# A change to a kernel

A Trainium2 kernel in raw Bass. Each change is traced through the code before it is run; then its result is given, and at the end why.

## The inputs

From the reference program:

~~~python
D_MODEL = 2048
BATCH = 1
SEQ = 256
DEPTH = 1
GLA_HEADS = 4
GLA_DK = D_MODEL // 16
GLA_DV = D_MODEL // 8
GLA_GATE_RANK = 16
GLA_GATE_TAU = 16.0
GLA_CHUNK = 64
CONV_WIDTH = 4
NSA_HEADS = 8
NSA_KV_HEADS = 2
NSA_GROUP = NSA_HEADS // NSA_KV_HEADS
NSA_HEAD_DIM = 128
CMP_BLOCK = 32
CMP_STRIDE = 16
CMP_HIDDEN = 128
SEL_BLOCK = 64
SEL_TOPK = 16
WINDOW = 512
Q_BLOCK = 128
D_FF = -(-8 * D_MODEL // (3 * 256)) * 256
EPS = 1e-6
NEG = -1e30
GLA_QK = GLA_HEADS * GLA_DK
GLA_VW = GLA_HEADS * GLA_DV
GLA_QKV = 2 * GLA_QK + GLA_VW
NSA_QW = NSA_HEADS * NSA_HEAD_DIM
NSA_KVW = NSA_KV_HEADS * NSA_HEAD_DIM
MIX_WIDTH = GLA_VW + NSA_QW
PROJ_SIZES = (GLA_QKV, GLA_GATE_RANK, GLA_VW, NSA_QW, NSA_KVW, NSA_KVW, NSA_KVW, NSA_KVW, NSA_KVW, NSA_KVW, 3 * NSA_HEADS)
PROJ_WIDTH = sum(PROJ_SIZES)
DEPTH_2 = 2
GRID_W = 64
CTX_LEN = 256
HEAD_DIM = 128
HALF_DIM = HEAD_DIM // 2
AXIS_FREQS = HEAD_DIM // 4
ROPE_THETA = 10000.0
N_HEADS_A = 8
N_KV_A = 2
N_HEADS_B = 8
N_KV_B = 2
def setup_inputs(seed=0):
    out = dict(first_inputs(seed))
    for name, value in second_inputs(seed + 1).items():
        if name != "x":
            out[name + "_2"] = value
    return out
def setup_inputs(seed=0):
    import zlib
    import numpy as np
    out = dict(_drawn_inputs(seed))
    spreads = {}
    factors = {'attn_norm_g': 4.352,
     'gla_gate_w2': 3.897,
     'gla_gate_b': 64.0,
     'gla_norm_g': 6.178,
     'nsa_q_norm_g': 8.0,
     'nsa_kc_norm_g': 46.251,
     'nsa_ks_norm_g': 8.0,
     'nsa_kw_norm_g': 8.0,
     'cmp_k_pos': 8.0,
     'ffn_norm_g': 10.877,
     'ev_pre_g_2': 3.793,
     'ev_post_g_2': 200.0,
     'ev_q_norm_2': 28.233,
     'ev_k_norm_2': 25.368,
     'ev_sink_2': 8.0,
     'od_mod_b_2': 9.674,
     'od_pre_g_2': 142.291,
     'od_post_g_2': 200.0,
     'cmp_v_pos': 8.0,
     'ev_mod_b_2': 4.012,
     'od_pool_scale_2': 22.47}
    for name, (base, spread) in spreads.items():
        noise = np.random.default_rng([zlib.crc32(name.encode()), seed]).standard_normal(out[name].shape)
        drawn = base * np.exp(spread * noise) if base else spread * noise
        out[name] = __import__('jax').numpy.asarray(drawn.astype(out[name].dtype))
    for name, factor in factors.items():
        out[name] = (out[name] * factor).astype(out[name].dtype)
    return out
~~~

## The kernel

This version passes the check below. Parts that the changes do not touch are left out, as marked.

~~~python
from contextlib import ExitStack
import numpy as np
import concourse.bass as bass
from concourse import mybir
F32 = mybir.dt.float32
F32R = mybir.dt.float32r
ACT = mybir.ActivationFunctionType
ALU = mybir.AluOpType
AX = mybir.AxisListType
P = 128
T = 256
TT = T // P
# ... lines 13 to 22 left out
FFN_TILES = 5632 // P
CHUNKS = (16, 16, 12)
assert sum(CHUNKS) == FFN_TILES
# ... lines 26 to 29 left out
STAGES = [("last", 1), ("conv", 16), ("gout", 8), ("nkv", 12), ("nq", 8), ("outg", 8), ("outn", 8),
          ("up0", 32), ("down0", 16), ("up1", 32), ("down1", 16), ("up2", 12), ("up2b", 12), ("down2", 16),
          ("ev_kv", 8), ("ev_q", 8), ("ev_q2", 8), ("ev_z", 16), ("ev_out", 16),
          ("od_u", 16), ("od_z", 16), ("pool", 4), ("od_out", 16)]
FIRST, COUNT = {}, {}
_s = 0
for _n, _c in STAGES:
    FIRST[_n], COUNT[_n] = _s, _c
# ... lines 38 to 47 left out
STORED = {n: FIRST[n] for n in FIRST}
STORED["pool"], STORED["od_z"] = FIRST["od_z"], FIRST["od_z"] + COUNT["pool"]
CMP_HALVES = 4
MOD_TILES = 96
MOD_GROUPS = {"up0": 0, "down0": 1, "up1": 2, "down1": 3, "up2": 4, "up2b": 5,
              "ev_kv": 6, "ev_q": 7, "ev_q2": 8, "ev_z": 9, "ev_out": 10, "od_z": 11}
SECOND = ("up0", "up1")
MOD_STAGES = list(MOD_GROUPS)
assert len(MOD_STAGES) == MOD_TILES // 8
def products(stage, k):
    if stage not in MOD_GROUPS:
        return ()
    n = COUNT[stage]
# ... lines 61 to 67 stand in the diff
    return sum(COUNT[n] for n in JOINT[:JOINT.index(stage)]) + k + 1
BOTH = (0, 1, 2, 3)
MOD_BANK = {"ev_kv": 4, "ev_q": 6, "ev_q2": 6, "ev_out": 7}
def mod_vecs(stage):
    return 2 if MOD_GROUPS[stage] in BOTH else 1
def mod_sums(stage, c):
    return sum(mod_vecs(n) for n in MOD_STAGES[:MOD_STAGES.index(stage)]) + c + 1
SUMS_OF = {"down0": "up0", "up1": "down0", "down1": "up1", "up2": "down1", "up2b": "up2", "down2": "up2b",
           "ev_q": "ev_kv", "ev_q2": "ev_q", "ev_z": "ev_q2", "ev_out": "ev_z"}
SUMS_STEP = {"ev_q2": 1, "ev_z": 1}
# ... lines 78 to 111 left out
def steps(eng, stage, body, first=0, last=0, splits=(), between=None):
    n = COUNT[stage]
# ... lines 114 to 163 left out
def half_width(i, s, c):
    short = c == 1 and FIRST["down2"] <= s < FIRST["down2"] + COUNT["down2"]
    return (CHUNKS[2] - 8) * P if short and isinstance(i, int) else HALF
def build(nc, x, ctx_in, w_main, w_side, cols_in, cons_in, gla_masks_in, counts_in, gate_w2_in, cmp_w2_in, out):
    stack = ExitStack()
    with stack:
        K = 1024
        sems = {}
        def S(name):
            if name not in sems:
                sems[name] = stack.enter_context(nc.semaphore(name))
            return sems[name]
# ... lines 176 to 178 left out
        RAW, HI, LO, SIDE, RES, B, A, PR, CO = (0, 16 * K, 32 * K, 48 * K, 64 * K, 80 * K, 112 * K, 144 * K, 189 * K)
# ... lines 180 to 187 left out
        b_act, a_act = ba_act[:, 0, :, :, :], ba_act[:, 1, :, :, :]
        a_hi, a_lo = a_act[:, :, 0, :], a_act[:, :, 1, :]
        b_hi, b_lo = b_act[:, :, 0, :], b_act[:, :, 1, :]
# ... lines 191 to 201 left out
        gate_w2 = small("gate_w2", [P, 512])
        cmp_w2 = small("cmp_w2", [P, 2, P])
# ... lines 204 to 226 left out
        od_rs = small("od_rs", [P, T])
# ... lines 228 to 273 left out
        c_den = at("c_den", n_small + 2208, [P, TT, 2])
        c_p = at("c_p", n_small + 2240, [P, 2, TT, 2, N_CMP])
        f_sum = at("f_sum", PR + 38 * K, [P, 2, T])
        f_sq = at("f_sq", PR + 41 * K, [P, 2, 2, T])
        up_x = at("up_x", PR + 36 * K, [P, 2, T])
        sg = at("sg", PR + 40 * K, [P, 1, T])
        gated = at("gated", PR + 41 * K, [P, 2, T])
        sq_tile = at("sq_tile", PR + 43 * K, [P, 2, T])
        sq_sum = at("sq_sum", PR + 40 * K, [P, T])
        low_b = at("low_b", PR + 36 * K, [P, 2, T])
        sum_b = at("sum_b", PR + 38 * K, [P, 2, T])
        e_ksq = at("e_ksq", PR + 16 * K, [P, 4, T])
        e_krs = at("e_krs", PR + 20 * K, [P, 4, T])
        e_krot = at("e_krot", PR + 24 * K, [P, 2, 2, T])
        e_qsq = at("e_qsq", A + 24 * K, [P, 2, 2, T])
        e_rot = at("e_rot", A + 28 * K, [P, 2, 2, T])
        e_prob = at("e_prob", PR + 32 * K, [P, 2, TT, 2, T])
        e_prob_t = at("e_prob_t", A + 16 * K, [P, 2, 4, TT, P])
        od_act = at("od_act", A, [P, 16, 2, T + 2], F32R)
        u_t = at("u_t", PR + K // 2, [P, 16, T])
        f_a = at("f_a", PR + 16 * K + K // 2, [P, 4, T + 8])
        f_b = at("f_b", PR + 21 * K, [P, 4, T + 8])
        pooled = at("pooled", PR + 26 * K, [P, 16, T])
        z_act = at("z_act", PR + 26 * K, [P, 16, T])
        ps = stack.enter_context(nc.psum_tensor("ps", [P, 8, 512], F32))
# ... lines 299 to 315 left out
        halves_used = S("halves_used")
# ... lines 317 to 320 left out
        silu_ready = S("silu_ready")
# ... lines 322 to 330 left out
        def _(sp):
# ... lines 332 to 342 left out
            sp.dma_start(gate_w2[0:16, :], gate_w2_in).then_inc(S("small_in"), 16)
            sp.dma_start(cmp_w2[:, :, :], cmp_w2_in).then_inc(S("small_in"), 16)
# ... lines 345 to 348 left out
            def loads(stage):
                s0, s1 = max(FIRST[stage], 2), FIRST[stage] + COUNT[stage]
                stored = 2 * (STORED[stage] - FIRST[stage])
# ... lines 352 to 360 left out
            for stage, count in STAGES:
                if FIRST[stage] < FIRST_LAYER:
                    continue
                loads(stage)
                if stage == "down0":
                    sp.wait_ge(dve_read, dve_reads("down0"))
# ... lines 367 to 375 left out
        def _(pool):
            def side_load(i, n, free):
                if free is not None:
                    pool.wait_ge(*free)
# ... lines 380 to 426 left out
            def loads_and_low(stage):
                m0 = group_start(stage) + 2
                for k in range(16):
                    side_load(0, m0 + k + 2 * CMP_HALVES, (mods_added, m0 + k - 1))
                    pool.wait_ge(S("low_out"), low_outs(stage, k))
# ... lines 432 to 435 left out
            mod_loads(2, group_start("down0") + 2)
            loads_and_low("down0")
            mod_loads(group_start("up1") + 2, group_start("down1") + 2)
            loads_and_low("down1")
            mod_loads(group_start("up2") + 2, group_start("ev_kv") + 2)
            for k in range(16):
                add_square(1, k)
            mod_loads(group_start("ev_kv") + 2, group_start("ev_out") + 2)
            mods_and_squares(group_start("ev_out") + 2, 2)
# ... lines 445 to 448 left out
        def _(pe):
# ... lines 450 to 470 left out
            def step(stage, i, k, act, kt=16, free=None, split=None):
                width = T + 2 if stage in ("od_u", "od_z") else T
                s = FIRST[stage] + k
                par = s % 2
                if free is not None:
                    pe.wait_ge(*free)
                for c in range(2):
                    if s == 1 and c == 1:
                        pe.wait_ge(S("x_diag"), 1)
                        pe.wait_ge(S("x_fd"), 3)
                        pe.matmul(ps[:, 2, 0:T], ones, x_diag[:, :, :], start=True, stop=True).then_inc(S("x_rb"), 1)
                    pe.wait_ge(lo_ready, i * 4 + (2 * s + c + 1))
                    nb = min(8, kt - 8 * c)
                    waits = split[0] if split else None
                    if stage in JOINT:
                        mm = joint_products(par, c, par, act, c == 0, c == 1, waits)
                    else:
                        mm = half_products(ps[:, par, 0:width], c, par, range(nb), *act, 8 * c, c == 0, c == 1, waits)
                    mm.then_inc(halves_used, 1)
            def half(stage, k, c, act, cols, kts, first, last, split=None):
                slot, bank = 2 * ((FIRST[stage] + k) % 2) + c, (FIRST[stage] + k) % 2
# ... lines 492 to 500 left out
            def context_first(chain):
                s, base = FIRST["ev_kv"], dve_reads("ev_kv")
# ... lines 503 to 510 left out
                for c in range(2):
                    for k in range(2):
                        mm = half("ev_kv", k, c, b_act, x_cols, range(8), c == 0, c == 1, ("norm_lo", normed("ev", -1)))
                        if (c, k) == (1, 1):
                            mm.then_inc(halves_used, 2)
                        elif k == 0:
                            mm.then_inc(halves_used, 1)
                for k in range(2):
                    next(chain)
            def both_inputs(k, chain):
                s, bank = FIRST["ev_kv"] + k, (FIRST["ev_kv"] + k) % 2
                pe.wait_ge(dve_read, dve_reads("ev_kv") + k - 1)
                for c in range(2):
# ... lines 524 to 531 left out
                    mm.then_inc(halves_used, 1)
# ... lines 533 to 548 left out
            def run(stage, act, kt=16, split=None, summed=None, chain=None, before=None, sums=True, start=0):
                base = dve_reads(stage)
                def body(i, k):
# ... lines 552 to 555 left out
                    step(stage, i, k, act, kt, None if base + k < 2 else (dve_read, i * 2 + (base + k - 1 if k >= 2 * start else base)),
# ... lines 557 to 563 left out
                        if 0 <= c < mod_vecs(SUMS_OF[stage]):
                            sum_mods(SUMS_OF[stage], c)
                steps(pe, stage, body,
                      first=COUNT[stage] if chain is not None else 2 if split or stage in SUMS_OF else 0)
                if summed is not None and sums:
                    norm_sums(summed)
            def run_z(stage, done, act, chain=None, reads=None):
                def body(i, k):
# ... lines 572 to 580 stand in the diff
                        next(chain)
                    if stage in SUMS_OF and k == SUMS_STEP.get(stage, 0):
                        sum_mods(SUMS_OF[stage], 0)
                steps(pe, stage, body, first=COUNT[stage] if chain is not None else 2 if reads is not None else 0)
            def turn(src_ap, bank, at_col, rows=P, ncols=P, base=0):
                return pe.transpose(ps[0:ncols, bank, at_col:at_col + rows], src_ap, ident[base:base + rows, base:base + rows])
            def sum_mods(stage, c):
                g = MOD_STAGES.index(stage)
# ... lines 589 to 607 left out
            def l1_chain():
# ... lines 609 to 638 left out
                for t in range(FIRST_LAYER):
                    if t == 2:
                        pe.wait_ge(S("small_in"), 64)
                        pe.wait_ge(dve_read, 1)
                        for h in range(4):
                            mm = pe.matmul(ps[:, 2 + h // 2, (h % 2) * T:(h % 2 + 1) * T], gate_w2[0:16, h * P:(h + 1) * P],
# ... lines 645 to 709 left out
                    if t == 36:
                        pe.wait_ge(S("n_hs"), 1)
                        pe.wait_ge(S("g_yr"), 3)
                        pe.matmul(ps[:, 7, T:T + 2 * N_CMP], cmp_w2[:, 0, :], hid[:, 0:2 * N_CMP], start=True, stop=True)\
                          .then_inc(S("n_kc"), 1)
                        for kv in range(2):
                            mm = pe.matmul(ps[0:N_CMP, 4, kv * P:(kv + 1) * P],
                                           hid[:, (2 + kv) * N_CMP:(3 + kv) * N_CMP], cmp_w2[:, 1, :], start=True, stop=True)
# ... lines 718 to 795 left out
            def run_out(stage, tile0):
                for k in range(COUNT[stage]):
                    s = FIRST[stage] + k
                    pe.wait_ge(dve_read, s - 1)
                    for c in range(2):
                        pe.wait_ge(lo_ready, 2 * s + c + 1)
                        half_products(ps[:, s % 2, c * T:(c + 1) * T], c, s % 2, range(8), b_hi, b_lo, tile0, True, True)\
                            .then_inc(halves_used, 1)
                    next(chain)
            chain = l1_chain()
            run("last", (a_hi, a_lo), split=[("x_lo", 0)], chain=chain)
            run("conv", (a_hi, a_lo), chain=chain)
            for stage in ("gout", "nkv"):
                run(stage, a_act, chain=chain)
            run("nq", (a_hi, a_lo), chain=chain)
# ... lines 811 to 826 left out
            for c, n in enumerate(CHUNKS):
# ... lines 828 to 830 left out
                if c == len(CHUNKS) - 1:
                    run("up2b", a_act)
                last = c == len(CHUNKS) - 1
                run(f"down{c}", (b_hi, b_lo) if last else b_act, kt=n, split=[("gate_lo", silus)],
                    chain=ctx_chain() if last else None)
            def ev_chain():
                kv_read, q_read = dve_reads("ev_kv"), dve_reads("ev_q")
# ... lines 838 to 897 left out
                        for tt in range(TT):
                            for n in range(4):
                                mm = turn(e_prob[:, h % 2, tt, n // 2, (n % 2) * P:(n % 2 + 1) * P], 4 + tt, n * P)
                        mm.then_inc(S("ea_t"), 1)
                    yield
            chain = ev_chain()
            pe.wait_ge(S("ctx_lo"), 8)
            context_first(chain)
            for k in range(2, COUNT["ev_kv"]):
# ... lines 907 to 913 stand in the diff
                    for tt in range(TT):
                        mm = turn(res[:, f, tt * P:(tt + 1) * P], 3 + (f // 2) % 4, tt * T + (f % 2) * P)
                    if f % 2:
                        mm.then_inc(S("res_t"), 1)
            def od_first(chain):
                s = FIRST["od_u"]
                sum_mods("ev_out", 0)
                pe.wait_ge(S("ev_res"), 1)
                turn_res(0)
                for q in range(4):
                    c = q // 2
                    for k in range(2):
# ... lines 926 to 935 left out
                        if (q, k) == (3, 1):
                            mm.then_inc(halves_used, 2)
                        elif q % 2 and k == 0:
                            mm.then_inc(halves_used, 1)
# ... lines 940 to 958 left out
            run_z("od_z", 16, od_pair, reads=dve_reads("od_z") - 2)
            base = dve_reads("pool")
            for g in range(4):
                s = FIRST["pool"] + g
# ... lines 963 to 966 left out
                for c in range(2):
                    pe.wait_ge(lo_ready, 2 * s + c + 1)
                    for n in range(2):
                        mm = half_products(ps[:, bank + c, n * T:(n + 1) * T], c, par, range(4 * n, 4 * n + 4),
                                           b_hi, b_lo, 4 * g, True, True)
                    mm.then_inc(halves_used, 1)
                if g == 0:
                    sum_mods("od_z", 0)
            pe.wait_ge(silu_ready, FFN_TILES + 33)
# ... lines 976 to 988 left out
            run("od_out", b_act, split=[("gate_lo", FFN_TILES + 16)], summed="od_post", chain=out_chain(), sums=False)
# ... lines 990 to 999 left out
        def gate_silu_steps(act, stage, silus, root):
            def extra(i, k):
                s = FIRST[stage] + k
                if s == FIRST["up0"] and isinstance(i, int):
                    root("ffn", rstd[:, :])
                    act.activation(warm[:, :], ident[:, 0:2], ACT.Silu).then_inc(silu_ready, 1)
                act.wait_ge(S("gate_y"), i + (silus + k // 2 + 1))
                if k % 2 == 0:
# ... lines 1008 to 1020 stand in the diff
            def hi(i, s, halves=(0, 1)):
                for c in halves:
                    slot = 2 * (s % 2) + c
                    act.wait_ge(raw_full[slot], i * 16 + 16 * (s // 2 + 1))
                    if s >= 2:
                        act.wait_ge(halves_used, i * 4 + (2 * s + c - 3))
                    n = half_width(i, s, c)
                    act.activation(w_hi[:, slot, 0:n], raw[:, slot, 0:n], ACT.Copy).then_inc(hi_ready, 1)
            def low_half(stage, i, k, dst):
                s = FIRST[stage] + k
                act.wait_ge(halves_used, i * 4 + (2 * s + 2))
# ... lines 1032 to 1037 left out
                if stage in ("up1", "up2") and isinstance(i, int) and k < 2:
                    act.wait_ge(S("low_added"), 16 * ("up1", "up2").index(stage) + 15 + k)
                act.activation(dst(k), ps[:, s % 2, T:2 * T], ACT.Copy).then_inc(S("low_out"), 1)
            def ahead(stage, first=0, extra=None, squared=None, of=None, chain=None, gate=None, low=None, rounded=1):
                base = dve_reads(stage)
                def square(i, k):
                    act.wait_ge(dve_read, i * 2 + (base + k + 1))
                    if stage in SUM_LAST:
                        act.activation(pr[:, k, :], sum_b[:, k % 2, :], ACT.Copy, scale=gate[:, k:k + 1])
                        src = sum_b[:, k % 2:k % 2 + 1, :]
                    elif of is None:
                        src = ps[:, (FIRST[stage] + k) % 2:(FIRST[stage] + k) % 2 + 1, 0:T]
                    else:
                        src = of[:, k:k + 1, :] if isinstance(i, int) else of[:, bass.ds(i * 2 + k, 1), :]
                    if not isinstance(i, int) or k >= 2:
                        act.wait_ge(S("squares_added"), i * 2 + (square_at(squared) + k - 1))
                    act.activation(sq_tile[:, k % 2:k % 2 + 1, :], src, ACT.Square).then_inc(S("squared"), 1)
                def body(i, k):
                    if FIRST[stage] + k + 1 < STEPS and (not isinstance(i, int) or k + 1 >= rounded):
                        hi(i, FIRST[stage] + k + 1)
                    if chain is not None:
                        next(chain)
                    if extra is not None:
                        extra(i, k)
                    if stage in SUM_LAST and k:
                        square(i, k - 1)
                    if low is not None:
                        low_half(stage, i, k, low)
                    if squared is not None and stage not in SUM_LAST and k:
                        square(i, k - 1)
                if squared is not None:
                    first = 4
                if chain is not None or stage in SUM_LAST:
                    first = COUNT[stage]
                steps(act, stage, body, first=first)
                if squared is not None:
                    square(0, COUNT[stage] - 1)
# ... lines 1075 to 1080 left out
            def shift_hi(name, y, dst, shift):
                for f in range(16):
                    act.wait_ge(S("norm_y"), scaled(name, f))
                    if shift is None:
                        ins = act.activation(dst[:, f, :], y[:, f, :], ACT.Copy)
# ... lines 1086 to 1088 left out
            def x_rounded(q):
                for f in range(4 * q, 4 * q + 4):
                    act.wait_ge(S("x_fd"), f // 2 + 1)
                    act.activation(a_hi[:, f, :], res[:, f, :], ACT.Copy, scale=col("attn_g", f)).then_inc(S("x_hi"), 1)
# ... lines 1093 to 1108 left out
            def l1_chain():
                for t in range(FIRST_LAYER):
                    if t == 0:
# ... lines 1112 to 1115 left out
                        act.activation(csil[:, :, :], col("cvec", 0, 32).rearrange("p (t c) -> p t c", c=2), ACT.Silu)\
                           .then_inc(S("csil"), 1)
                    h = nsa_head(t, 4)
                    if h is not None:
                        act.wait_ge(S("at_pv"), h + 1)
                        act.activation(b_hi[:, 8 + h, :], ps[:, 7, 0:T], ACT.Copy).then_inc(S("mix_hi"), 1)
# ... lines 1122 to 1139 left out
                    if t == 9:
                        act.wait_ge(dve_read, 9)
                        act.activation(pr[:, 0:8, :], pr[:, 0:8, :], ACT.Silu).then_inc(S("g_silu"), 1)
# ... lines 1143 to 1148 left out
                    if t == 13:
                        act.wait_ge(S("g_kt"), 1)
                        act.activation(k_tok[:, :, :], ps[:, 2:4, :], ACT.Copy).then_inc(S("g_ktok"), 1)
                    if t == 17:
                        act.wait_ge(dve_read, 17)
                        act.activation(pr[:, 8:16, :], pr[:, 8:16, :], ACT.Silu).then_inc(S("g_silu"), 1)
                    if t == 18:
                        act.wait_ge(S("g_vt"), 1)
                        for tt in range(TT):
                            bank = (2, 6)[tt]
                            act.activation(v_tok[:, tt, :], ps[:, bank:bank + 2, :].rearrange("p a n -> p (a n)"), ACT.Copy)\
# ... lines 1160 to 1165 left out
                    if t == 27:
                        act.wait_ge(dve_read, 25)
                        act.activation(pr[:, GOUT:GOUT + 8, :], pr[:, GOUT:GOUT + 8, :], ACT.Silu).then_inc(S("g_silu"), 1)
# ... lines 1169 to 1171 left out
                    if 33 <= t < 37:
                        h = t - 33
                        act.wait_ge(S("g_yr"), h + 1)
                        act.activation(b_hi[:, 2 * h:2 * h + 2, :], g_y[:, h % 2, :, :], ACT.Copy).then_inc(S("g_hi"), 1)
# ... lines 1176 to 1178 left out
                    if t == 36:
                        act.wait_ge(cmp_used, 2 * CMP_HALVES)
                        act.activation(hid[:, :].rearrange("p (a b) -> p a b", a=2),
                                       ps[:, 7, 0:64].rearrange("p (a b) -> p a b", a=2)[:, :, 0:2 * N_CMP], ACT.Silu)\
# ... lines 1183 to 1188 left out
                    if t == 38:
                        act.wait_ge(S("n_vt"), 1)
                        act.activation(v_nsa[:, :, :, :], ps[:, 2:4, :].rearrange("p a (f n) -> p a f n", f=4), ACT.Copy)\
# ... lines 1192 to 1213 left out
                    if h is not None:
# ... lines 1215 to 1218 left out
                        act.activation(pt_first[:, b, :, 0:P], ps[:, 4, 0:T].rearrange("p (a n) -> p a n", a=2), ACT.Copy)
                        act.activation(pt_cmp[:, b, :], ps[0:N_CMP, 4, T:2 * T], ACT.Copy)
                        act.activation(pt_first[:, b, :, P:T], ps[:, 5, 0:T].rearrange("p (a n) -> p a n", a=2), ACT.Copy)
                        act.activation(pt_second[:, b, :, :], ps[:, 5, T:2 * T].rearrange("p (a n) -> p a n", a=2), ACT.Copy)\
# ... lines 1223 to 1235 left out
                    if t > FIRST["outn"]:
                        ffn_tiles(t - FIRST["outn"] - 1)
                    yield
            def ffn_tiles(k):
                act.wait_ge(dve_read, dve_reads("outn") + k + 1)
                for f in (2 * k, 2 * k + 1):
                    act.activation(a_hi[:, f, :], res[:, f, :], ACT.Copy, scale=col("ffn_g", f)).then_inc(S("norm_hi"), 1)
# ... lines 1243 to 1246 left out
            for stage in ("last", "conv"):
                ahead(stage, chain=chain)
            ahead("gout", chain=chain, low=lambda k: pr[:, GOUT + k, :])
            ahead("nkv", chain=chain, low=lambda k: pr[:, NKC + k, :])
            for stage in ("nq", "outg", "outn"):
                ahead(stage, chain=chain)
            ffn_tiles(7)
            def ctx_chain():
                for t in range(16):
# ... lines 1256 to 1264 left out
                    if 0 <= g < 8:
                        act.wait_ge(S("ctx_y"), g + 1)
                        act.activation(a_hi[:, 2 * g:2 * g + 2, :], ctx_y[:, g % 2, :, :], ACT.Copy)\
                           .then_inc(S("ctx_hi"), 1)
                    yield
            for c, n in enumerate(CHUNKS):
                ahead(f"up{c}", extra=gate_silu_steps(act, f"up{c}", sum(CHUNKS[:c]), root), first=2,
                      low=lambda k: up_x[:, k % 2, :])
                if c == len(CHUNKS) - 1:
                    ahead("up2b", extra=gate_silu_steps(act, "up2b", sum(CHUNKS[:c]) + 6, root),
                          low=lambda k: up_x[:, k % 2, :])
                if c < len(CHUNKS) - 1:
                    ahead(f"down{c}", first=2, low=lambda k: up_x[:, k % 2, :])
                else:
                    ahead(f"down{c}", squared="ev", of=res, chain=ctx_chain())
            hi(0, FIRST["ev_kv"] + 1)
            root("ev", rstd[:, :])
            shift_hi("ev", sq, b_hi, lambda f: mods[:, f, 0:1])
            def ev_chain():
                kv_read, q_read = dve_reads("ev_kv"), dve_reads("ev_q")
                for t in range(SLOTS):
# ... lines 1286 to 1293 left out
                    if t in (5, 9):
                        g = t // 8
                        act.wait_ge(S("e_vt"), g + 1)
                        for src in range(2):
                            t0 = 8 * src + 4 * g + 2
                            act.activation(pr[:, t0:t0 + 2, :], ps[:, 6 + src, :].rearrange("p (f t) -> p f t", f=2),
                                           ACT.Copy).then_inc(S("e_vtok"), 1)
# ... lines 1301 to 1313 left out
                    if h is not None:
# ... lines 1315 to 1317 left out
                        for tt in range(TT):
                            act.activation(e_prob_t[:, h % 2, :, tt, :], ps[:, 4 + tt, :].rearrange("p (a n) -> p a n", a=4),
                                           ACT.Copy).then_inc(S("ea_pt"), 1)
                    h = head_at(t, 4)
                    if h is not None:
                        act.wait_ge(S("ea_pv"), h + 1)
                        act.activation(pr[:, 16 + h, :], ps[:, 7, 0:T], ACT.Copy).then_inc(S("ea_out"), 1)
# ... lines 1325 to 1332 left out
                                           ACT.Exp, bias=at_nb[:, b + tt:b + tt + 1],
                                           scale=q_rs[:, tt, h:h + 1] if h < 8 else SCALE,
                                           accum_out=at_den[:, b + tt:b + tt + 1]).then_inc(S("ea_exp"), 1)
                        if h >= 8:
                            act.activation(at_sink[:, b:b + 2], at_nb[:, b:b + 2], ACT.Exp,
                                           bias=col("sink", h - 8)).then_inc(S("ea_se"), 1)
                    yield
            chain = ev_chain()
# ... lines 1341 to 1347 stand in the diff
                        act.activation(warm[:, :], ident[:, 0:2], ACT.Sqrt)
                    if t == 15:
                        hi(0, FIRST["od_u"] + 1, (0,))
                    yield
            ahead("ev_out", squared="ev_post", gate=ev_gate, chain=ev_out_chain(), low=lambda k: low_b[:, k % 2, :])
            hi(0, FIRST["od_u"] + 1, (1,))
            root_of_sums("ev_post", ps[:, 2, 0:T], rstd[:, :])
            for q in range(4):
                act.wait_ge(S("ev_res"), q + 1)
                for f in range(4 * q, 4 * q + 4):
                    act.activation(od_act[:, f, 0, 2:T + 2], res[:, f, :], ACT.Copy, scale=od_gain[:, f:f + 1])\
                       .then_inc(S("norm_hi"), 1)
                act.activation(sq2[:, 4 * q:4 * q + 4, :], res[:, 4 * q:4 * q + 4, :], ACT.Square).then_inc(S("od_sq"), 1)
            hi(0, FIRST["od_u"] + 2, (0,))
            root_of_sums("od", ps[:, 2, 0:T], od_rs[:, :])
            hi(0, FIRST["od_u"] + 2, (1,))
            hi(0, FIRST["od_u"] + 3)
            def pool_chain():
                for t in range(32):
                    if t in (3, 5, 6, 8):
                        q = (3, 5, 6, 8).index(t)
                        for g in (2 * q, 2 * q + 1):
                            act.wait_ge(S("res_t"), g + 1)
                            act.activation(res_tok[:, g, :, :], ps[:, 3 + g % 4, :].rearrange("p (a t) -> p a t", a=TT),
                                           ACT.Copy).then_inc(S("res_tok"), 1)
                    if t in POOL_DONE:
                        g = POOL_DONE.index(t)
                        act.wait_ge(S("pool_y"), g + 1)
                        act.activation(b_hi[:, 4 * g:4 * g + 4, :], pooled[:, 4 * g:4 * g + 4, :], ACT.Copy)\
                           .then_inc(S("pool_hi"), 1)
                    yield
            def u_shift(i, k):
                if k:
                    act.wait_ge(dve_read, dve_reads("od_u") + k)
                    act.activation(u_t[:, k - 1, :], u_t[:, k - 1, :], ACT.Identity, bias=od_shift[:, k - 1:k])\
# ... lines 1383 to 1389 stand in the diff
            ahead("od_u", extra=u_shift, chain=chain, rounded=4)
            u_shift(0, COUNT["od_u"])
            act.activation(warm[:, :], ident[:, 0:2], ACT.Silu)
            ahead("od_z", extra=z_silu, chain=chain)
            z_silu(0, COUNT["od_z"])
            for g in range(4):
                hi(0, FIRST["pool"] + g + 1)
                for n in range(0, 4, 2):
                    act.wait_ge(S("od_y"), 4 * g + n + 2)
                    act.activation(b_hi[:, 4 * g + n:4 * g + n + 2, :], pr[:, 4 * g + n:4 * g + n + 2, :], ACT.Copy)\
                       .then_inc(S("od_hi"), 1)
            def out_chain():
                for t in range(16):
                    g = t // 2 - 2
                    if t % 2 == 0 and g in KEPT:
                        act.wait_ge(S("y_t"), 2 * g + 2)
                        act.activation(y_tok[:, g, :, :], ps[:, turned_bank(g), :].rearrange("p (a t) -> p a t", a=TT),
                                       ACT.Copy).then_inc(S("y_tok"), 1)
# ... lines 1408 to 1410 left out
            ahead("od_out", squared="od_post", gate=od_gate, chain=out_chain(), low=lambda k: low_b[:, k % 2, :])
            root_of_sums("od_post", ps[:, 2, 0:TT], o_rs[:, :])
        @block.vector
        def _(dve):
# ... lines 1415 to 1451 left out
            def reading(stage, read, first=0, chain=None, after=None, rounded=1):
                def body(i, k):
                    s = FIRST[stage] + k
                    if stage == "ev_q":
                        next(chain)
                    if s + 1 < STEPS and (not isinstance(i, int) or k + 1 >= rounded):
                        lo(i, s + 1)
                    if stage in ("ev_kv", "ev_q2", "ev_z"):
                        next(chain)
                    if stage in SUMS_OF and isinstance(i, int):
                        c = k - SUMS_STEP.get(stage, 0) - 1
                        if 0 <= c < mod_vecs(SUMS_OF[stage]):
                            read_mods(SUMS_OF[stage], c)
                    if chain is not None:
                        next(chain)
                    if isinstance(i, int) or k < DT:
                        for m in products(stage, k):
                            add_mod(stage, i, m)
                    if read is not None:
                        dve.wait_ge(halves_used, i * 4 + (2 * s + 2))
                        read(i, k, s % 2)
                grouped = stage in MOD_GROUPS
                if grouped:
                    first = COUNT[stage] if COUNT[stage] != DT else max(first, 3)
                steps(dve, stage, body, first=COUNT[stage] if chain is not None else first)
                if after is not None:
                    after()
            def tile(t, i, k):
                return t[:, k:k + 1, :] if isinstance(i, int) else t[:, bass.ds(i * 2 + k, 1), :]
            def psum_tile(bank):
                return ps[:, bank:bank + 1, 0:T]
# ... lines 1483 to 1515 left out
            def x_rest(g):
                for f in range(2 * g, 2 * g + 2):
                    dve.wait_ge(S("x_hi"), f + 1)
                    dve.scalar_tensor_tensor(out=a_lo[:, f, :], in0=res[:, f, :], scalar=col("attn_g", f),
                                             in1=a_hi[:, f, :].bitcast(F32), op0=ALU.mult, op1=ALU.subtract)\
# ... lines 1521 to 1566 left out
            def sum_read(stage, t0):
                def read(i, k, bank):
                    dve.wait_ge(S("low_out"), low_outs(stage, k))
                    y = pr[:, t0 + k:t0 + k + 1, :]
                    dve.tensor_tensor(y, psum_tile(bank), y, ALU.add).then_inc(dve_read, 1)
                return read
            def gated_read(gate):
                def read(i, k, bank):
                    g = gate[:, k:k + 1] if isinstance(i, int) else gate[:, bass.ds(i * 2 + k, 1)]
                    dve.tensor_scalar(tile(pr, i, k), psum_tile(bank), g, None, ALU.mult).then_inc(dve_read, 1)
                return read
            def both_read(stage, name):
                def read(i, k, bank):
                    dve.wait_ge(S("low_out"), low_outs(stage, k))
                    if k >= 2:
                        dve.wait_ge(S("squared"), square_at(name) + k - 1)
                    dve.tensor_tensor(sum_b[:, k % 2:k % 2 + 1, :], psum_tile(bank), low_b[:, k % 2:k % 2 + 1, :], ALU.add)\
                       .then_inc(dve_read, 1)
                return read
            def od_read(dst, at, done):
                def read(i, k, bank):
                    b = 5 + k if dst is u_t and k < 2 else bank
                    dve.tensor_tensor(dst[:, k, :], ps[:, b, 2:T + 2], od_rs[:, :], ALU.mult)
                    dve.tensor_copy(od_shift[:, at + k:at + k + 1], ps[:, b, 0:1]).then_inc(done, 1)
                return read
            def scaled_sum_read(stage, t0):
                def read(i, k, bank):
                    dve.wait_ge(S("low_out"), low_outs(stage, k))
                    y = pr[:, t0 + k:t0 + k + 1, :]
                    then(dve.tensor_tensor(y, psum_tile(bank), y, ALU.add))
                    dve.tensor_tensor(y, y, rstd_row, ALU.mult).then_inc(dve_read, 1)
                return read
            def scaled_read(t0):
                def read(i, k, bank):
                    dve.tensor_tensor(tile(pr, i, k + t0), psum_tile(bank), rstd_row, ALU.mult).then_inc(dve_read, 1)
                return read
            flat = "p a t -> p (a t)"
            def l1_chain():
# ... lines 1605 to 1650 left out
                for t in range(FIRST_LAYER):
# ... lines 1652 to 1715 left out
                    if 34 <= t < 38:
                        h = t - 34
                        dve.wait_ge(S("g_hi"), h + 1)
                        dve.tensor_tensor(b_lo[:, 2 * h:2 * h + 2, :], g_y[:, h % 2, :, :],
                                          b_hi[:, 2 * h:2 * h + 2, :].bitcast(F32), ALU.subtract).then_inc(S("g_out"), 1)
# ... lines 1721 to 1838 left out
                    if h is not None:
                        dve.wait_ge(S("mix_hi"), h + 1)
                        dve.tensor_tensor(b_lo[:, 8 + h, :], ps[:, 7, 0:T], b_hi[:, 8 + h, :].bitcast(F32), ALU.subtract)\
# ... lines 1842 to 1844 left out
            reading("last", scaled_read(LAST), chain=chain)
            reading("conv", conv_read, chain=chain)
            reading("gout", scaled_sum_read("gout", GOUT), chain=chain)
            reading("nkv", scaled_sum_read("nkv", NKC), chain=chain)
            reading("nq", scaled_read(NQ), chain=chain)
            def add_res(stage):
                def read(i, k, bank):
                    if stage in LOW_ADDED:
                        dve.wait_ge(S("low_out"), i * 2 + low_outs(stage, k))
                    dve.tensor_tensor(tile(res, i, k), psum_tile(bank), tile(res, i, k), ALU.add).then_inc(dve_read, 1)
                return read
            def ffn_rest(i, k):
# ... lines 1857 to 1859 left out
                dve.scalar_tensor_tensor(out=tile(a_lo, i, k), in0=tile(res, i, k), scalar=gain,
                                         in1=tile(a_hi, i, k).bitcast(F32), op0=ALU.mult, op1=ALU.subtract)\
# ... lines 1862 to 1875 left out
            reading("outg", out_read(True), chain=chain)
            reading("outn", out_read(False), chain=chain, after=ffn_last)
            dve.memset(x_part[:, :, :], 0.0).then_inc(S("gate_y"), 1)
            gate_hi = S("gate_hi")
            def split_out(i, per, n, other, dst_k, dst=(b_hi, b_lo)):
                y = gated[:, dst_k % per:dst_k % per + 1, :]
                dve.wait_ge(silu_ready, i * per + (n + 2))
                dve.tensor_tensor(y, other, sg[:, 0:1, :], ALU.mult).then_inc(S("gate_y"), 1)
                dve.wait_ge(S("gate_y"), i * per + (n + 2))
# ... lines 1885 to 1889 left out
            def ctx_chain():
                for t in range(16):
# ... lines 1892 to 1923 left out
                    if 0 <= g < 8:
                        dve.wait_ge(S("ctx_hi"), g + 1)
                        dve.tensor_tensor(a_lo[:, 2 * g:2 * g + 2, :], ctx_y[:, g % 2, :, :],
                                          a_hi[:, 2 * g:2 * g + 2, :].bitcast(F32), ALU.subtract).then_inc(S("ctx_lo"), 1)
                    yield
            for c, n in enumerate(CHUNKS):
                done = sum(CHUNKS[:c])
                for name, tile0 in ((f"up{c}", 0), ("up2b", 6)):
                    if name == "up2b" and c < len(CHUNKS) - 1:
                        continue
                    def up_read(i, k, bank, name=name, done=done, tile0=tile0):
                        if name == "up0" and k == 0 and isinstance(i, int):
                            mean_to_rstd("ffn", ps[:, 2, 0:T], rstd[:, :], D)
                        y = up_x[:, k % 2:k % 2 + 1, :]
                        dve.wait_ge(S("low_out"), low_outs(name, k))
                        then(dve.tensor_tensor(y, psum_tile(bank), y, ALU.add))
                        dve.tensor_tensor(y, y, rstd_row, ALU.mult).then_inc(dve_read, 1)
                        if k % 2:
                            dve.wait_ge(dve_read, i * 2 + (dve_reads(name) + k + 1))
                            split_out(i, 1, done + tile0 + k // 2, up_x[:, 1:2, :], tile0 + k // 2)
                    reading(name, up_read)
                if c:
                    dve.wait_ge(S("low_added"), 16 * c)
                reading(f"down{c}", add_res(f"down{c}"), chain=ctx_chain() if c == len(CHUNKS) - 1 else None)
            lo(0, FIRST["ev_kv"] + 1)
            norm("ev", res, sq, lambda f: ev_gain[:, f, 0:1], lambda f: mods[:, f, 0:1], b_hi, b_lo)
            def kv_read(i, k, bank):
                dve.tensor_copy(pr[:, k:k + 9:8, :], ps[:, bank, :].rearrange("p (a t) -> p a t", a=2)).then_inc(dve_read, 1)
            def ev_chain():
# ... lines 1953 to 1971 left out
                for t in range(SLOTS):
# ... lines 1973 to 2016 left out
                    if j is not None:
                        if j < 4:
                            dve.wait_ge(S("e_qsqr"), j + 1)
                        rope(2 + j, 16 + 2 * j, dve_reads("ev_q") + 2 * j + 2, e_rot[:, j % 2, :, :], j < 4)
# ... lines 2021 to 2038 left out
                    yield
            chain = ev_chain()
            reading("ev_kv", kv_read, chain=chain, rounded=2)
            reading("ev_q", sum_read("ev_q", 16), chain=chain)
            reading("ev_q2", sum_read("ev_q2", 24), chain=chain)
            def z_read(done, k0, dst):
                def read(i, k, bank):
                    other = tile(pr, i, k + k0)
# ... lines 2047 to 2053 stand in the diff
            dve.scalar_tensor_tensor(out=od_gain[:, :], in0=mods[:, 64:80, 0], scalar=1.0,
                                     in1=col("od_pre", 0, 16), op0=ALU.add, op1=ALU.mult)
            shift = mods[:, 48:64, 0:1].to_broadcast([P, 16, 2])
            then(dve.tensor_copy(od_act[:, :, 0, 0:2], shift))
            dve.tensor_tensor(od_act[:, :, 1, 0:2], shift, od_act[:, :, 0, 0:2].bitcast(F32), ALU.subtract)
            one_over("ev_post", rstd[:, :])
            def scale_post(q):
                part = slice(4 * q, 4 * q + 4)
                dve.tensor_tensor(sq2[:, part, :], pr[:, part, :], cbc(rstd[:, :], 4), ALU.mult).then_inc(S("ev_post_y"), 1)
# ... lines 2063 to 2074 left out
            for q in range(4):
                add_post(q)
                if q == 2:
                    lo(0, FIRST["od_u"] + 1, (1,))
# ... lines 2079 to 2081 left out
            lo(0, FIRST["od_u"] + 2, (0,))
            read_mods("ev_out")
            one_over("od", od_rs[:, :])
            lo(0, FIRST["od_u"] + 2, (1,))
            lo(0, FIRST["od_u"] + 3)
# ... lines 2087 to 2103 left out
            def pool_chain():
                for t in range(32):
# ... lines 2106 to 2108 left out
                    if t - 1 in POOL_DONE:
                        g = POOL_DONE.index(t - 1)
                        dve.wait_ge(S("pool_hi"), g + 1)
                        dve.tensor_tensor(b_lo[:, 4 * g:4 * g + 4, :], pooled[:, 4 * g:4 * g + 4, :],
                                          b_hi[:, 4 * g:4 * g + 4, :].bitcast(F32), ALU.subtract).then_inc(S("pool_lo"), 1)
# ... lines 2114 to 2116 left out
            reading("od_u", od_read(u_t, 0, dve_read), chain=chain, rounded=4)
            reading("od_z", od_read(z_act, 16, S("z_sum")), chain=chain)
            def od_rest(g):
                for n in range(0, 4, 2):
                    f = slice(4 * g + n, 4 * g + n + 2)
                    dve.wait_ge(S("od_hi"), 2 * g + n // 2 + 1)
                    dve.tensor_tensor(b_lo[:, f, :], pr[:, f, :], b_hi[:, f, :].bitcast(F32), ALU.subtract)\
                       .then_inc(S("gate_lo"), 2)
            for g in range(4):
                s = FIRST["pool"] + g
                lo(0, s + 1)
                dve.wait_ge(halves_used, 2 * s + 2)
                dve.wait_ge(silu_ready, FFN_TILES + 17 + 4 * (g + 1))
# ... lines 2130 to 2140 left out
            reading("od_out", both_read("od_out", "od_post"), first=COUNT["od_out"])
# ... lines 2142 to 2192 left out
def _pack(a):
# ... lines 2194 to 2196 left out
    gout = w[:, 2064:3088]
# ... lines 2198 to 2202 left out
    parts = [_tiles(np.concatenate([gla, gout, nq, ks, kw, kc, vc, vs, vw, last], axis=1)),
# ... lines 2204 to 2240 left out
    cmp_w2 = np.stack([np.asarray(a["cmp_k_w2"])[0], np.asarray(a["cmp_v_w2"])[0]], axis=1)
    return {
        "x_in": np.asarray(a["x"])[0], "ctx_tok": np.asarray(a["ctx_2"])[0], "w_main": w_main, "w_side": w_side,
        "cols_in": cols, "cons_in": cons, "masks_in": masks, "counts_tab": counts,
        "gate_w2_in": np.asarray(a["gla_gate_w2"])[0], "cmp_w2_in": cmp_w2,
# ... lines 2246 to 2257 left out
~~~

## The check

Each version is built for the chip and then run in the instruction-level simulator with its race detector on. The run must end, and the outputs must be finite and agree with the reference within bounds. A version can fail by a data race, a semaphore race, a deadlock, NaN or inf, wrong values, a read of memory that it has not written, or a refusal by the build. The simulator fills memory that was never written with NaN and refuses most reads of bytes that still belong to an earlier tile.

## Change 1, to the kernel above

~~~diff
--- before.py
+++ after.py
@@ -61,7 +61,7 @@
     if stage in SECOND:
         return (k // 2,) if k % 2 else ()
     return range(DT * k // n, DT * (k + 1) // n)
-JOINT = ("gout", "nkv", "up0", "down0", "up1", "down1", "up2", "up2b", "ev_q", "ev_q2", "ev_out", "od_out")
+JOINT = ("gout", "nkv", "up0", "down0", "up1", "down1", "up2", "up2b", "ev_q", "ev_q2", "ev_z", "ev_out", "od_out")
 LOW_ADDED = ("down0", "down1")
 SUM_LAST = ("ev_out", "od_out")
 def low_outs(stage, k):
@@ -572,9 +572,9 @@
                     if reads is not None and isinstance(i, int) and k < 2:
                         pe.wait_ge(dve_read, reads + k + 1)
                     if stage == "ev_z":
-                        step(stage, i, k, act, free=(silu_ready, i * 2 + (FFN_TILES + done + k)))
+                        step(stage, i, k, act, free=(S("z_sum"), k - 1) if k >= 2 else None)
                     elif reads is None or k >= 2 or not isinstance(i, int):
-                        step(stage, i, k, act, free=(S("z_sum"), i * 2 + (k - 1)))
+                        step(stage, i, k, act, free=(S("z_sum"), i * 2 + (COUNT["ev_z"] + k - 1)))
                     else:
                         step(stage, i, k, act)
                     if chain is not None:
@@ -907,7 +907,7 @@
                 both_inputs(k, chain)
             run("ev_q", b_act, chain=chain)
             run("ev_q2", b_act, chain=chain)
-            run_z("ev_z", 0, (b_hi, b_lo), chain=chain)
+            run_z("ev_z", 0, b_act, chain=chain)
             run("ev_out", a_act, split=[("gate_lo", FFN_TILES)], summed="ev_post")
             def turn_res(q):
                 for f in range(4 * q, 4 * q + 4):
@@ -1008,13 +1008,6 @@
                     return
                 act.wait_ge(dve_read, i * 2 + (dve_reads(stage) + k))
                 act.activation(sg[:, 0, :], up_x[:, 0, :], ACT.Silu).then_inc(silu_ready, 1)
-            return extra
-        def z_silu_steps(act, stage, done):
-            def extra(i, k):
-                s = FIRST[stage] + k
-                act.wait_ge(halves_used, i * 4 + (2 * s + 2))
-                act.wait_ge(S("gate_y"), i * 2 + (FFN_TILES + done + k + 1))
-                act.activation(sg[:, 0, :], ps[:, s % 2, 0:T], ACT.Silu).then_inc(silu_ready, 1)
             return extra
         @block.scalar
         def _(act):
@@ -1341,7 +1334,19 @@
             ahead("ev_kv", chain=chain, rounded=2)
             ahead("ev_q", chain=chain, low=lambda k: pr[:, 16 + k, :])
             ahead("ev_q2", chain=chain, low=lambda k: pr[:, 24 + k, :])
-            ahead("ev_z", extra=z_silu_steps(act, "ev_z", 0), chain=chain)
+            def ev_z_silu(k):
+                act.wait_ge(S("z_sum"), k + 1)
+                act.wait_ge(S("gate_y"), FFN_TILES + k + 1)
+                act.activation(sg[:, 0, :], sum_b[:, k % 2, :], ACT.Silu).then_inc(silu_ready, 1)
+            def ev_z_low(i, k):
+                act.wait_ge(halves_used, 2 * (FIRST["ev_z"] + k) + 2)
+                if k >= 2:
+                    act.wait_ge(S("z_sum"), k - 1)
+                act.activation(low_b[:, k % 2, :], ps[:, (FIRST["ev_z"] + k) % 2, T:2 * T], ACT.Copy).then_inc(S("low_out"), 1)
+                if k:
+                    ev_z_silu(k - 1)
+            ahead("ev_z", extra=ev_z_low, chain=chain)
+            ev_z_silu(COUNT["ev_z"] - 1)
             def ev_out_chain():
                 for t in range(16):
                     if t == 10:
@@ -1383,7 +1388,7 @@
                        .then_inc(S("u_ready"), 1)
             def z_silu(i, k):
                 if k:
-                    act.wait_ge(S("z_sum"), k)
+                    act.wait_ge(S("z_sum"), COUNT["ev_z"] + k)
                     act.activation(z_act[:, k - 1, :], z_act[:, k - 1, :], ACT.Silu, bias=od_shift[:, 15 + k:16 + k])\
                        .then_inc(silu_ready, 1)
             chain = pool_chain()
@@ -2047,7 +2052,15 @@
                     dve.wait_ge(S("ea_out"), k + 1)
                     split_out(i, 2, FFN_TILES + done + k, other, k, dst)
                 return read
-            reading("ev_z", z_read(0, 16, (a_hi, a_lo)), chain=chain)
+            gated_z = z_read(0, 16, (a_hi, a_lo))
+            def z_sum_read(i, k, bank):
+                dve.wait_ge(S("low_out"), low_outs("ev_z", k))
+                dve.tensor_tensor(sum_b[:, k % 2:k % 2 + 1, :], psum_tile(bank), low_b[:, k % 2:k % 2 + 1, :], ALU.add)\
+                   .then_inc(S("z_sum"), 1)
+                if k:
+                    gated_z(i, k - 1, None)
+            reading("ev_z", z_sum_read, chain=chain)
+            gated_z(0, COUNT["ev_z"] - 1, None)
             reading("ev_out", both_read("ev_out", "ev_post"), first=COUNT["ev_out"])
             lo(0, FIRST["od_u"] + 1, (0,))
             dve.wait_ge(S("mods_read"), MOD_STAGES.index("ev_z") + 1)
~~~

### Trace

1. The hunks in order.
- `JOINT` gains "ev_z", which alters `low_outs` for ev_out and od_out and the product form used in `step`.
- `run_z` replaces the silu_ready guard by z_sum for ev_z, and offsets od_z's z_sum by 16.
- The ev_z call passes `b_act` instead of the pair.
- `z_silu_steps` goes. It read ps[:, s % 2, 0:T] into sg.
- ACT gets `ev_z_low` (PSUM T:2T into low_b) and `ev_z_silu` (sum_b into sg).
- `z_silu` has its z_sum wait raised by 16.
- DVE gets `z_sum_read` (PSUM plus low_b into sum_b, increments z_sum), with the gating one step late.

2. Stage numbers. Summing STAGES: up0 61, down0 93, up1 109, down1 141, up2 157, up2b 169, down2 181, ev_kv 197, ev_q 205, ev_q2 213, ev_z 221, ev_out 237, od_u 253. ev_z step 0 has s = 221, bank 1; step 1 is bank 0; step 15 is s = 236, bank 0.

3. Does low_out stay in step? The ACT stream increments it in the order ev_q (8), ev_q2 (8), ev_z (16), ev_out (16), and `low_outs` sums COUNT in JOINT order plus k + 1. ev_z sits in the same place in both. The ev_out wait moves up by 16, matched by the 16 increments of `ev_z_low`.

4. silu_ready and gate_y. The warm-up gives silu_ready 1 and the FFN 44, so 45 before ev_z. `split_out` with n = 44 + k waits for 46 + k, reached by silu k. gate_y starts at 1 from the memset and is 45 after the FFN; `ev_z_silu(k)` waits for 45 + k, so split k - 1 has read sg. For k = 0 that is 45; for k = 15 it is 60, given by split 14. The totals after ev_z are as before, so `FFN_TILES + 33` still stands.

5. Can the three engines block each other? Middle trip k = 7. PE waits z_sum >= 6, given by sum 5. ACT low 7 waits halves_used and z_sum >= 6, increments low_out, then silu 6 waits z_sum >= 7 (sum 6) and gate_y 51 (split 5). DVE sum 7 waits low_out, then split 6 waits silu 6. DVE has issued sum 6 and split 5 before its trip 7, and ACT issues silu 6 after low 7, which DVE's sum 7 needs. No cycle there. At the end ACT runs silu 15 after `ahead`, and DVE runs `gated_z(0, 15)` after `reading`; silu 15 needs z_sum 16 and gate_y 60, both earlier in DVE's order. These printed waits form no cycle.

6. Reuse of the double buffers within ev_z. low_b[k % 2] is rewritten after z_sum >= k - 1, meaning sum k - 2 has read it. sum_b[k % 2] is rewritten by sum k; its reader is silu k - 2, and DVE's trip k - 1 ran split k - 2, which waited for silu_ready 44 + k, given by silu k - 2. Both are covered within the stage.

7. PSUM. PE step k waits z_sum >= k - 1, so bank s % 2 has been summed, and the sum waited for the low copy. For k < 2 free is None. Step 0 then rests on lo_ready for s = 221, which DVE issues in ev_q2's trip 7 after read 6; the Trainium skill gives VectorE a strict FIFO queue and has the next op wait for the pipe to empty, though it warns that this is not a data-visibility fence. ev_out step 0 (s = 237, bank 1) has free `dve_read, base - 1`, already met, and likewise rests on lo(237), issued after sum 14. These are thin orderings, but the removed guard for k = 0 and 1 (44 and 45) was already met too.

8. z_sum at od_z: 16 counts from ev_z, then od_z's. `COUNT["ev_z"] + k - 1` and `COUNT["ev_z"] + k` match. Lines 963 to 966 and 2116 are left out; another z_sum user there is not visible.

9. Who else holds the bytes of low_b and sum_b while ev_z runs? low_b is `at("low_b", PR + 36 * K, [P, 2, T])`: 2 * 256 * 4 = 2 KiB, PR + 36K to 38K. sum_b is PR + 38K to 40K. The other tensors of the second layer: e_ksq 16K to 20K, e_krs 20K to 24K, e_krot 24K to 28K. `e_prob = at("e_prob", PR + 32 * K, [P, 2, TT, 2, T])` holds 2 * 2 * 2 * 256 * 4 = 8 KiB: PR + 32K to 40K. Slot h % 2 = 1 is PR + 36K to 40K. It is exactly low_b plus sum_b. sg (40K) and gated (41K), all that the old ev_z used there, lie outside.

10. Is e_prob live during ev_z? `ev_z` is run with `chain=chain` on PE, ACT and DVE, so the attention chain continues through it. Heads 8 to 15 take q from `sum_read("ev_q2", 24)`: pr tile 31 for the last head is summed only by the read of ev_q2's step 7, when ev_z is next. So head 15, an odd head, can only be scored, exponentiated and transposed in ev_z's trips. Its Exp writes e_prob slot 1, PE reads `e_prob[:, h % 2, tt, ...]` in `turn`, and ACT copies the turned result afterwards.

11. Does any wait keep the new writes away? Ahead of their buffer writes, `ev_z_low` waits only halves_used and z_sum, and `z_sum_read` only halves_used and low_out. Neither names ea_t, ea_exp or ea_pt. Every trip from k = 0 writes 1 KiB of PR + 36K..38K from ACT and 1 KiB of PR + 38K..40K from DVE. PE's `turn` of an odd head comes by `next(chain)` after step k's halves_used increment, and DVE's sum k needs only that increment and the low copy. So DVE's sum_b write and PE's transpose read of the same bytes run with no order between them. The exact slot of each head (`head_at`) is left out, but head 15 cannot lie before ev_z and every trip rewrites the region.

12. Would the values survive even with a lucky order? Exp and transpose are separate pipeline phases in the chain, so low_b or sum_b data would land in the probabilities, and Exp would overwrite low or summed values. Wrong numbers follow as a second fault.

13. Weighing. The counts and cycles hold; the fault is the overlap of low_b and sum_b with e_prob slot 1 while odd heads are in flight. The first report expected is an unordered pair of accesses from different engines on PR + 36K to 40K, before any output is compared. Wrong values rank second.

Verdict before the run: it fails with a data race (chance of passing: 5 in 100).

### Result

The version failed with a data race.

~~~text
RaceCondition: Single-core race (core 0)
WRITE(low_b_141) without proper synchronization with prior op WRITE(e_prob_148) which is DVE instruction #1701, but this WRITE is only synchronized with DVE instructions through #1694.
Prior Instruction I-17334 : DVE TensorScalarPtr wait:S[dve_link]>=279 out=[dt.float32@e_prob_148_set+1024:[[2048, 128], [1, 512]]] in=[dt.float32@e_prob_148_set+1024:[[2048, 128], [1, 512]], dt.float32@at_coef_74_set+2:[[16, 128], [1, 1]]] op0=AluOpType.mult reverse0=False op1=AluOpType.bypass reverse1=False apply_transpose=False is_tensor_scalar_addr=False is_scalar_tensor_tensor=False is_tensor_tensor_scan=False negate_second_output=False 
Current Instruction I-12746 : ACT Activation wait:S[halves_used]>=444 out=[dt.float32@low_b_141_set:[[512, 128], [1, 256]]] in=[dt.float32@ps_set+768:[[4096, 128], [1, 256]], 0, 1, 0] func=ActivationFunctionType.Copy  update:S[low_out]++1
~~~

## Trying a fix

Steps 9 to 11 found this fault. ACT's I-12746 waits for `halves_used` 444, which is 2 * 221 + 2, so it is low copy 0. DVE's I-17334 scales e_prob from element 1024, the odd slot. DVE #1701 lies beyond the covered #1694. A repair needs other bytes for both buffers; the value tiles of heads 0 to 7 serve after `ea_pv` 8.

~~~diff
--- before.py
+++ after.py
@@ -1338,10 +1338,12 @@
                 act.wait_ge(S("z_sum"), k + 1)
                 act.wait_ge(S("gate_y"), FFN_TILES + k + 1)
-                act.activation(sg[:, 0, :], sum_b[:, k % 2, :], ACT.Silu).then_inc(silu_ready, 1)
+                act.activation(sg[:, 0, :], pr[:, 10 + k % 2, :], ACT.Silu).then_inc(silu_ready, 1)
             def ev_z_low(i, k):
                 act.wait_ge(halves_used, 2 * (FIRST["ev_z"] + k) + 2)
+                if k == 0:
+                    act.wait_ge(S("ea_pv"), 8)
                 if k >= 2:
                     act.wait_ge(S("z_sum"), k - 1)
-                act.activation(low_b[:, k % 2, :], ps[:, (FIRST["ev_z"] + k) % 2, T:2 * T], ACT.Copy).then_inc(S("low_out"), 1)
+                act.activation(pr[:, 2 + k % 2, :], ps[:, (FIRST["ev_z"] + k) % 2, T:2 * T], ACT.Copy).then_inc(S("low_out"), 1)
                 if k:
                     ev_z_silu(k - 1)
@@ -2056,5 +2058,5 @@
             def z_sum_read(i, k, bank):
                 dve.wait_ge(S("low_out"), low_outs("ev_z", k))
-                dve.tensor_tensor(sum_b[:, k % 2:k % 2 + 1, :], psum_tile(bank), low_b[:, k % 2:k % 2 + 1, :], ALU.add)\
+                dve.tensor_tensor(pr[:, 10 + k % 2:11 + k % 2, :], psum_tile(bank), pr[:, 2 + k % 2:3 + k % 2, :], ALU.add)\
                    .then_inc(S("z_sum"), 1)
                 if k:
~~~

Tiles 2, 3, 10 and 11 of `pr` lie clear of e_prob, and as values of the first head group they are likely dead after head 7. The `ea_pv` wait orders ACT after those reads, and `low_out` carries that order to DVE. The double-buffer waits still apply, and no count changes. Risks are a late head 7 that makes the new wait a cycle, a left-out reader of these tiles, and a left-out `z_sum` wait. The first two look unlikely from the printed head order. Chance of passing: 77 in 100.

The patched version passed the check.

The run confirms that the new places for both buffers and the `ea_pv` wait pass the check; the patched version was not run on a chip. It cures the overlap and keeps all of the change. The printed ACT lines put the first group's turned values in `pr` tiles 2, 3, 10 and 11. That only heads 0 to 7 read them rests on left-out lines, though the text before the patch states it flatly. The try also speaks of a printed head order, but `head_at` is left out. That the new wait forms no cycle is settled by the run and not by the printed code. Nor does a repair strictly need other bytes: waits against each user of the odd slot would also order the writes, if they formed no cycle. No run tested the `ea_pv` wait alone, so its need is unproven.

## Why change 1 failed

A wait on `halves_used` comes from PE and says nothing of DVE's later work on the probabilities. A buffer declared at a fixed address is free in a stage only if neither a chain still running there nor other work not yet ordered against it holds those bytes, or a wait or an explicit drain covers each such user. Before the change ev_z read PSUM straight into `sg` at PR + 40K, outside `e_prob`.

A chip could be harmed too: the Trainium skill's overview says engines are parallel and unsynchronised access to the same memory is a real hazard.

The trace in hindsight. The forecast was right. Steps 9 and 10 decided it, and they hold, as does step 11's reading of which semaphores the new writes wait for.

Step 11 spelled out `sum_b` against PE's transpose. The reported pair is ACT's `low_b` copy against a DVE multiply whose code is left out. Step 11 states flatly that the pair it named is unordered, but that rests on left-out DVE chain lines, and `head_at` is left out too.

The first result settles that odd-slot work is still unordered with ev_z's first trip. Step 12's wrong values were not seen, since the race was reported first; they would come from the same overlap, which the patched version lacks.

To carry over. When a stage is given scratch buffers already declared at fixed addresses, compute their byte ranges against every tensor used by a chain still running in that stage, or by other work not yet ordered against it. Then look for an order against each such user, by a direct wait or by way of another engine.
